# A change to a kernel

A Trainium2 kernel in raw Bass for eight cores. Each change is traced through the code before it is run; then its result is given, and at the end why.

## The inputs

From the reference program:

~~~python
D_MODEL = 1024
BATCH = 8
SEQ = 2048
DEPTH = 1
DEC_BATCH = 32
DEC_SEQ = 16
S5_GROUP = 16
S5_GROUPS = 32
S5_WIDTH = S5_GROUP * S5_GROUPS
S5_STATE = 64
LRU_WIDTH = D_MODEL
LRU_HEADS = 16
LRU_HEAD_DIM = LRU_WIDTH // LRU_HEADS
LRU_C = 8.0
CONV_W = 4
IN_COLS = 2 * S5_WIDTH + 2 * LRU_WIDTH + 2 * D_MODEL
EPS = 1e-6
DT_MIN = 1e-3
DT_MAX = 1e-1
def setup_inputs(seed: int = 0) -> dict:
    key = jax.random.key(seed)
    ks = jax.random.split(key, 32)
    f = jnp.float32
    nrm = lambda k, s, sc: sc * jax.random.normal(k, s, f)
    x_prompt = nrm(ks[0], (BATCH, SEQ, D_MODEL), 1.0)
    x_sample = nrm(ks[1], (DEC_BATCH, DEC_SEQ, D_MODEL), 1.0)
    state_s5 = nrm(ks[2], (DEPTH, DEC_BATCH, S5_GROUPS, S5_STATE, 2), 0.3)
    state_lru = nrm(ks[3], (DEPTH, DEC_BATCH, LRU_WIDTH), 0.5)
    state_conv = nrm(ks[4], (DEPTH, DEC_BATCH, CONV_W - 1, LRU_WIDTH), 1.0)
    ln_gain = 1.0 + nrm(ks[5], (DEPTH, D_MODEL), 0.05)
    w_in = nrm(ks[6], (DEPTH, D_MODEL, IN_COLS), D_MODEL ** -0.5)
    s5_lambda_re = -0.5 * jnp.exp(nrm(ks[7], (DEPTH, S5_GROUPS, S5_STATE), 0.05))
    s5_lambda_im = (math.pi * jnp.arange(S5_STATE, dtype=f)[None, None, :]
                    + nrm(ks[8], (DEPTH, S5_GROUPS, S5_STATE), 0.02))
    s5_log_dt = jax.random.uniform(ks[9], (DEPTH, S5_GROUPS), f,
                                   math.log(DT_MIN), math.log(DT_MAX))
    s5_b_re = nrm(ks[10], (DEPTH, S5_GROUPS, S5_STATE, S5_GROUP), (2.0 * S5_GROUP) ** -0.5)
    s5_b_im = nrm(ks[11], (DEPTH, S5_GROUPS, S5_STATE, S5_GROUP), (2.0 * S5_GROUP) ** -0.5)
    s5_c_re = nrm(ks[12], (DEPTH, S5_GROUPS, S5_GROUP, S5_STATE), S5_STATE ** -0.5)
    s5_c_im = nrm(ks[13], (DEPTH, S5_GROUPS, S5_GROUP, S5_STATE), S5_STATE ** -0.5)
    s5_d = nrm(ks[14], (DEPTH, S5_GROUPS, S5_GROUP), 1.0)
    w_glu = nrm(ks[15], (DEPTH, S5_WIDTH, S5_WIDTH), S5_WIDTH ** -0.5)
    b_glu = nrm(ks[16], (DEPTH, S5_WIDTH), 0.01)
    conv_w = nrm(ks[17], (DEPTH, CONV_W, LRU_WIDTH), CONV_W ** -0.5)
    conv_b = nrm(ks[18], (DEPTH, LRU_WIDTH), 0.01)
    lru_wa = nrm(ks[19], (DEPTH, LRU_HEADS, LRU_HEAD_DIM, LRU_HEAD_DIM), LRU_HEAD_DIM ** -0.5)
    lru_ba = nrm(ks[20], (DEPTH, LRU_HEADS, LRU_HEAD_DIM), 0.01)
    lru_wx = nrm(ks[21], (DEPTH, LRU_HEADS, LRU_HEAD_DIM, LRU_HEAD_DIM), LRU_HEAD_DIM ** -0.5)
    lru_bx = nrm(ks[22], (DEPTH, LRU_HEADS, LRU_HEAD_DIM), 0.01)
    a_c = jax.random.uniform(ks[23], (DEPTH, LRU_WIDTH), f, 0.9, 0.999)
    a_base = a_c ** (1.0 / LRU_C)
    lru_lambda = jnp.log(a_base) - jnp.log1p(-a_base)
    w_pa = nrm(ks[24], (DEPTH, S5_WIDTH, D_MODEL), S5_WIDTH ** -0.5)
    w_pb = nrm(ks[25], (DEPTH, LRU_WIDTH, D_MODEL), LRU_WIDTH ** -0.5)
    w_out = nrm(ks[26], (DEPTH, D_MODEL, D_MODEL), D_MODEL ** -0.5)
    final_gain = 1.0 + nrm(ks[27], (D_MODEL,), 0.05)
    return {'x_prompt': x_prompt, 'x_sample': x_sample, 'state_s5': state_s5,
            'state_lru': state_lru, 'state_conv': state_conv, 'ln_gain': ln_gain,
            'w_in': w_in, 's5_lambda_re': s5_lambda_re, 's5_lambda_im': s5_lambda_im,
            's5_log_dt': s5_log_dt, 's5_b_re': s5_b_re, 's5_b_im': s5_b_im,
            's5_c_re': s5_c_re, 's5_c_im': s5_c_im, 's5_d': s5_d, 'w_glu': w_glu,
            'b_glu': b_glu, 'conv_w': conv_w, 'conv_b': conv_b, 'lru_wa': lru_wa,
            'lru_ba': lru_ba, 'lru_wx': lru_wx, 'lru_bx': lru_bx, 'lru_lambda': lru_lambda,
            'w_pa': w_pa, 'w_pb': w_pb, 'w_out': w_out, 'final_gain': final_gain}
~~~

## The kernel

This version passes the check below. Parts that the changes do not touch are left out, as marked.

~~~python
import numpy as np
import concourse.bass as bass
import concourse.mybir as mybir
from concourse.bass_utils import run_bass_kernel_spmd
F32 = mybir.dt.float32
BF16 = mybir.dt.bfloat16
I32 = mybir.dt.int32
AF = mybir.ActivationFunctionType
ALU = mybir.AluOpType
NCORES = 8
D = 1024
NTOK = 2048 + 64
NT, HB, NU = 704, 352, 3
NC = NT // 8
NPC = 80
NBLK, NPAIR = 17, 9
RING = 8
NXR = 12
PAD, GB = 4, 358
NG = 2 * NT + 2 * GB
NCP = NC
TWO_PI = float(2 * np.pi)
KZ, KC, K1, K8, NK = 0, 8, 8, 15, 16
FV_CW, FV_CB, FV_BA, FV_BX, FV_LAM, FV_BG, FV_LNG, NFV = 0, 32, 40, 48, 56, 64, 68, 76
class Arena:
    def __init__(self, ap, off=0):
        self.ap = ap
        self.off = off
    def take(self, shape, dt=F32):
        n = int(np.prod(shape[1:]))
        words = (n + 1) // 2 if dt == BF16 else n
        assert self.off + words <= self.ap.shape[1], (self.off, words, self.ap.shape)
        v = self.ap[:, self.off:self.off + words]
        self.off += words
        if dt != F32:
            v = v.bitcast(dt)
        if len(shape) == 3:
            v = v.rearrange("p (a b) -> p a b", b=shape[2])
        elif len(shape) == 4:
            v = v.rearrange("p (a b c) -> p a b c", b=shape[2], c=shape[3])
        return v
class Chain:
    def __init__(self, eng, sem):
        self.eng, self.sem, self.n, self.prior = eng, sem, 0, None
    def ready(self):
        if self.prior is not None:
            self.eng.wait_ge(*self.prior)
        return self.eng
    def put(self, ins, sem=None):
        if sem is None:
            self.n += 1
            ins.then_inc(self.sem, 1)
            self.prior = (self.sem, self.n)
        else:
            ins.then_inc(sem, 1)
            self.prior = (sem, 1)
ZBS = 13
ZCS = (0, 1, 1, 1, 1, 2, 2, 3, 0)
GLU_Z = {(0, 2): (0, 0), (1, 2): (1, 0)}
GLU_REC = {1: (0, 1), 2: (1, 1), 3: (0, 2), 4: (1, 2)}
def zb_at(stage, a, b):
    for n in range(a, b):
        yield stage, n // 3, n % 3
def zcs_of(j):
    a = ZBS + sum(ZCS[:j])
    return zb_at("zc", a, a + ZCS[j])
def glu_of(j):
    if j in GLU_REC:
        yield ("glu",) + GLU_REC[j]
# ... lines 70 to 197 left out
FRONT = ("norm", "ua", "za", "zb", "ub", "merge", "out")
COLS = {"ua": 0, "za": 4, "ub": 8, "zb": 16, "ga": 24, "gb": 32, "pa": 40, "pb": 48}
# ... lines 200 to 217 left out
def build_program():
    nc = bass.Bass("TRN2", target_bir_lowering=False)
    def din(name, shape, dt=F32):
        return nc.dram_tensor(name, list(shape), dt, kind="ExternalInput").ap()
    def dout(name, shape, dt=F32):
        return nc.dram_tensor(name, list(shape), dt, kind="ExternalOutput").ap()
    def dmid(name, shape, dt):
        return nc.dram_tensor(name, list(shape), dt, kind="Internal").ap()
    def sb(name, shape, dt=F32):
        return nc.alloc_sbuf_tensor(name, list(shape), dt).ap()
    def sem(name):
        return nc.alloc_semaphore(name)
# ... lines 230 to 257 left out
    ybz_w = sb("ybz_w", [128, 8448])
    gz_w = sb("gz_w", [128, 4224])
    ring = [sb(f"ring{i}", [128, 1024], BF16) for i in range(RING)]
    wab_w = sb("wab_w", [128, 1024])
# ... lines 262 to 274 left out
    R = sb("R", [128, 24512])
    slot = [nc.alloc_psum_tensor(f"slot{i}", [128, 1024], F32).ap() for i in range(4)]
    szb = ybz_w.bitcast(BF16).rearrange("p (j t) -> p j t", j=8)
    sza = gz_w.bitcast(BF16).rearrange("p (j t) -> p j t", j=4)
    wa_bd = wab_w[:, 0:512].bitcast(BF16).rearrange("p (a b) -> p a b", b=128)
    wx_bd = wab_w[:, 512:1024].bitcast(BF16).rearrange("p (a b) -> p a b", b=128)
    w_glu = glu_w.bitcast(BF16).rearrange("p (a b) -> p a b", b=512)
    A = Arena(R)
# ... lines 283 to 292 left out
    BcT = A.take([128, 16, 2, 128], BF16)
    Cc2 = A.take([128, 16, 2, 128], BF16)
    sga = [R[:, off:off + 1056].bitcast(BF16) for off in [4224 + 1056 * k for k in range(4)] + [1056 * k for k in range(4)]]
    A = Arena(R, T_off)
# ... lines 297 to 299 left out
    A = Arena(R, T_off)
    ma = [A.take([128, NT]) for _ in range(2)]
    mb = [A.take([128, NT]) for _ in range(2)]
    sgb = [A.take([128, NT], BF16) for _ in range(2)]
    mT = A.take([128, 8, NTOK], BF16)
    xr = [A.take([128, D]) for _ in range(3)]
    fg = A.take([128, D])
    xr += [glu_w, wab_w] + [R[:, 1056 * k:1056 * k + D] for k in range(3)] + [gz_w[:, D * k:D * k + D] for k in range(4)]
    w_out = R[:, 4224:4224 + 4096].bitcast(BF16).rearrange("p (a b) -> p a b", b=1024)
    junkB = ybz_w[:, 0:512].bitcast(BF16)
    xt = [R[:, 2816 + 1024 * i:2816 + 1024 * i + 1024] for i in range(4)]
    ln = wab_w
    b2 = glu_w[:, 0:512].rearrange("p (r a b) -> p r a b", r=2, b=16)
    c2 = glu_w[:, 512:1024].rearrange("p (r a b) -> p r a b", r=2, b=16)
    Gz = [ybz_w[:, 2048 * r:2048 * r + 2048].rearrange("p (a b c) -> p a b c", a=16, b=8) for r in range(2)]
    A = Arena(ybz_w, 4224)
    junk = [A.take([128, D], BF16) for _ in range(2)]
    TA, TB = (A.take([128, 8, 8, 16]) for _ in range(2))
    dmask = A.take([128, 512])
    Kv = TA.rearrange("p a b c -> p (a b c)")[:, 0:256].bitcast(BF16)
    A = Arena(R[:, T_off:T_end])
    PWre, PWim = (A.take([128, 16, NK]) for _ in range(2))
    Bre, Bim = (A.take([128, 16, 16]) for _ in range(2))
    xsb = [A.take([128, D], BF16) for _ in range(8)]
    A = Arena(R[:, K_off:])
    KA, KG, MAG = (A.take([128, 16, NK]) for _ in range(3))
    pNI = A.take([128, 16, NK], I32)
    pNF, pHS, PC, PS_, FRK = (A.take([128, 16, NK]) for _ in range(5))
    tb = A.take([128, 16, 16])
    CHT = A.take([128, 16, NC])
    cNI, FRC, cHS = CS.bitcast(I32), CC, CC
    A = Arena(small)
    prm = A.take([128, 3, 16])
    kvec = A.take([128, NK])
    cvec = A.take([128, NC])
    dt_, are, angt, nr, t1, t2, den, cre, cim, FRK8 = (A.take([128, 16]) for _ in range(10))
    yv, av, xv, zv, z2, pv = (A.take([128, 8]) for _ in range(6))
    lam_re, lam_im, logdt = prm[:, 0, :], prm[:, 1, :], prm[:, 2, :]
    ncim = sb("ncim", [128, 16, 16])
    tmpR, tmpI = small[:, 0:40].rearrange("p (a b) -> p a b", b=5), small[:, 40:80].rearrange("p (a b) -> p a b", b=5)
    front, side, wl = tables()
    place = {key: n for n, key in enumerate(wl)}
    def bc_last(ap2, n):
        return ap2.unsqueeze(2).broadcast_to([128, ap2.shape[1], n])
    def bc_mid(ap2, n):
        return ap2.unsqueeze(1).broadcast_to([128, n, ap2.shape[1]])
    def grp(ap4, two, gi):
        return ap4[two * 64:two * 64 + 64, gi, :, :].rearrange("p a b -> p (a b)")
    def rows_of(b):
        return min(128, NTOK - 128 * b), 128 * b
    def fs(key):
        return slot[front[key] % 2]
    def ss(key):
        return slot[2 + side[key] % 2]
    def halves(ps):
        return ps.rearrange("p (b x) -> p b x", b=2)[:, :, 0:HB]
    def two(ap):
        return ap.rearrange("p (b x) -> p b x", b=2)
    def unit(ap, u):
        return ap[:, NT * u:NT * u + NT]
    def wide(u):
        return HB if u < 2 else GB
    def tap_in(key, u, w):
        return fs(key).rearrange("p (b x) -> p b x", b=2)[:, :, 1 + w:1 + w + wide(u)]
    def sample_v(key):
        return fs(key)[:, 798:874].rearrange("p (s l) -> p s l", l=19)
    def part(ap, u):
        return ap[:, NT * u:NT * u + 2 * wide(u)]
    def gaps(ap):
        return ap[:, 2048:NG].rearrange("p (s l) -> p s l", l=19)
    def gated(key, u):
        return ss(key).rearrange("p (b x) -> p b x", b=2)[:, :, 0:wide(u)]
    s_fvl = sem("fvl")
    s_par, s_ln, s_small, s_mid = (sem(n) for n in ("par", "lnl", "smalls", "mid"))
    s_glw, s_wab = sem("glw"), sem("wab")
    s_vs, s_dt, s_ka, s_mag, s_fr, s_hs, s_ch, s_hs2, s_av, s_xv, s_r8 = (
        sem(n) for n in ("vs", "dt", "ka", "mag", "fr", "hs", "ch", "hs2", "avd", "xvd", "r8d"))
    s_pw, s_gz, s_bce, s_c2, s_nc, s_kv, s_te = (
        sem(n) for n in ("pw", "gz", "bce", "c2d", "ncd", "kvd", "te"))
    s_id = sem("idl")
    s_xl = [sem(f"xl{i}") for i in range(4)]
    s_sq, s_sd, s_rcp, s_xb, s_hT, s_pad = (sem(n) for n in ("sq", "sd", "rcp", "xb", "hTd", "pad"))
    s_f, s_s = sem("f"), sem("s")
    s_wd = [sem(f"wd{i}") for i in range(RING)]
    s_ua, s_za, s_zb, s_ga = (sem(n) for n in ("uad", "zad", "zbd", "gad"))
    s_du = [sem(f"du{u}") for u in range(NU)]
    s_u8 = [sem(f"u8{u}") for u in range(NU)]
    s_dy = [sem(f"dy{u}") for u in range(NU)]
    s_ya = [sem(f"ya{u}") for u in range(NU)]
    s_zd, s_z1, s_v, s_spf, s_sp, s_ge, s_gsg, s_gtm, s_yg = (
        sem(n) for n in ("zd", "z1", "v", "spf", "spd", "ge", "gsgd", "gtmd", "yg"))
    s_ub, s_hp, s_cv, s_xcb, s_r, s_i, s_a2, s_a, s_q, s_g1, s_gg, s_gap, s_scan, s_yb, s_hst = (
        sem(n) for n in ("ubd", "hp", "cv", "xcbd", "r", "i", "a2d", "a", "q", "g1", "ggd", "gapd", "scan", "ybd", "hstd"))
    s_tgb, s_ma, s_mb, s_mT, s_wo, s_fg = (sem(n) for n in ("tgb", "mad", "mbd", "mTd", "wo", "fgd"))
    s_xr = [sem(f"xr{i}") for i in range(NXR)]
    s_yst = [sem(f"yst{i}") for i in range(NXR)]
    s_ra, s_sqB, s_sdB, s_rcB, s_fin, s_out = (sem(n) for n in ("ra", "sqB", "sdB", "rcB", "fin", "outs"))
    fdone, sdone = [], []
    for stage, k, u in plan():
# ... lines 399 to 435 left out
        def xrload(b):
            n, r0 = rows_of(b)
            e.dma_start(out=xr[b % NXR][0:n, :], in_=x_all[r0:r0 + n, :]).then_inc(s_xr[b % NXR], 16)
        def xload(b):
            n, r0 = rows_of(b)
            if b >= 4:
                e.wait_ge(s_xb, b - 3)
            e.dma_start(out=xt[b % 4][0:n, :], in_=x_all[r0:r0 + n, :]).then_inc(s_xl[b % 4], 16)
# ... lines 444 to 493 left out
    def pe(e):
        def bank_ab(key):
            f = front[key]
            if f >= 2:
                e.wait_ge(*fdone[f - 2])
            return fs(key)
        def bank_cd(key):
            s = side[key]
            if s >= 2:
                e.wait_ge(*sdone[s - 2])
            return ss(key)
        def chunk(name, k, u):
            n = place[name, k]
            if u == 0:
                e.wait_ge(s_wd[n % RING], 16 * (n // RING + 1))
            return ring[n % RING].rearrange("p (a b) -> p a b", b=128)
        def win(name, k, u, out):
            w = chunk(name, k, u)
            t0 = PAD + NT * u
            for h in range(2):
                for kk in range(8):
                    m = e.matmul(out[:, 512 * h:512 * h + HB], lhsT=w[:, kk, :], rhs=hT[:, kk, t0:t0 + HB], start=kk == 0, stop=kk == 7)
                t0 += HB
            return m
        e.wait_ge(s_id, 16)
        e.wait_ge(s_pad, 3)
        for stage, k, u in plan():
# ... lines 521 to 560 left out
            elif stage == "kv":
                psv = bank_cd((stage, k, u, 0)).rearrange("p (w x) -> p w x", w=2)
                e.wait_ge(s_nc, 1)
                for gp in range(16):
                    for w in range(2):
# ... lines 566 to 592 left out
            elif stage == "y":
                if u == 0:
                    e.wait_ge(s_te, 8)
                    e.wait_ge(s_c2, 4)
                e.wait_ge(s_sp, 2 * u + k + 1)
                for q in range(2):
                    psv = bank_cd((stage, k, u, q)).rearrange("p (b x) -> p b x", b=2)[:, :, 0:HB].rearrange("p b (g c) -> p b g c", g=4)
                    i = 2 * k + q
                    for term in range(3):
                        for gl in range(4):
                            for w in range(2):
                                g = 8 * i + 2 * gl + w
                                gp, h = 4 * i + gl, slice(64 * w, 64 * w + 64)
                                if term == 0:
                                    m = e.matmul(psv[:, w, gl, :], lhsT=Toep[:, 16 * w + gp, :], rhs=U8[u][:, g % 8, g // 8, :], start=gl == 0, stop=False)
                                else:
                                    m = e.matmul(psv[:, w, gl, :], lhsT=Cc2[h, gp, term - 1, :], rhs=Sp[k][term - 1][h, 4 * q + gl, :], start=False, stop=term == 2 and gl == 3)
                    m.then_inc(s_s, 1)
            elif stage == "glu":
# ... lines 612 to 622 left out
            elif stage in ("gr", "gi"):
                if n3 == 0:
                    e.wait_ge(s_wab, 32)
                e.wait_ge(s_xcb, n3 + 1)
                w = wa_bd if stage == "gr" else wx_bd
                out = bank_cd((stage, k, u, 0))
                for h in range(2):
# ... lines 630 to 665 left out
    def act(e):
        e.dma_start(out=prm, in_=s5prm_h).then_inc(s_par, 16)
        e.dma_start(out=kvec, in_=kvec_h).then_inc(s_par, 16)
        e.dma_start(out=fvec, in_=fvec_h).then_inc(s_fvl, 16)
        e.dma_start(out=b2, in_=s5b_h).then_inc(s_small, 16)
        e.dma_start(out=c2, in_=s5c_h).then_inc(s_small, 16)
        def squares(p):
            for b in range(2 * p, min(2 * p + 2, NBLK)):
                m, _ = rows_of(b)
                e.wait_ge(s_xl[b % 4], 16 * (b // 4 + 1))
                if b >= 2:
                    e.wait_ge(s_sq, b - 1)
                e.activation(out=junk[b % 2][0:m, :], in_=xt[b % 4][0:m, :], func=AF.Square, accum_out=statA[0:m, b % 4, 0:1]).then_inc(s_sq, 1)
        def roots(p):
            m, _ = rows_of(2 * p)
            st = statA[0:m, 2 * p % 4:2 * p % 4 + min(2, NBLK - 2 * p), :]
            e.wait_ge(s_sq, min(2 * p + 2, NBLK))
            e.activation(out=st[:, :, 1], in_=st[:, :, 0], func=AF.Sqrt, bias=1e-6, scale=1.0 / D).then_inc(s_sd, 1)
        e.wait_ge(s_par, 32)
        e.activation(out=dt_, in_=logdt, func=AF.Exp).then_inc(s_dt, 1)
        e.wait_ge(s_ka, 1)
        e.activation(out=MAG, in_=KA, func=AF.Exp).then_inc(s_mag, 1)
        e.wait_ge(s_av, 1)
        e.activation(out=xv, in_=av, func=AF.Exp, scale=-1.0).then_inc(s_xv, 1)
        squares(0)
        e.wait_ge(s_fr, 1)
        e.activation(out=PS_, in_=FRK, func=AF.Sin, scale=TWO_PI).then_inc(s_hs, 1)
        e.activation(out=pHS, in_=FRK, func=AF.Sin, scale=TWO_PI / 2).then_inc(s_hs, 1)
        roots(0)
        squares(1)
        roots(1)
        for stage, k, u in plan("act"):
            key = (stage, k, u)
            n = 3 * k + u
            if stage in ("ua", "za", "zb", "ub", "merge"):
                e.wait_ge(s_f, front[key] + 1)
            if stage == "norm":
                e.wait_ge(s_f, front[key] + 1)
                r0 = PAD + 256 * k
                psv = fs(key).bitcast(BF16).rearrange("p (b k t) -> p b k t", b=2, t=128)
                if k < NPAIR - 1:
                    e.copy(out=hT[:, :, r0:r0 + 256].rearrange("p k (b t) -> p b k t", b=2), in_=psv).then_inc(s_hT, 1)
                else:
                    e.copy(out=hT[:, :, r0:r0 + 64], in_=psv[:, 0, :, 0:64]).then_inc(s_hT, 1)
                if k + 2 < NPAIR:
                    squares(k + 2)
                    roots(k + 2)
                if k == 8:
                    e.wait_ge(s_ch, 1)
                    e.activation(out=CS, in_=FRC, func=AF.Sin, scale=TWO_PI).then_inc(s_hs2, 1)
                    e.wait_ge(s_hs2, 1)
                    e.activation(out=cHS, in_=FRC, func=AF.Sin, scale=TWO_PI / 2).then_inc(s_hs2, 1)
                    e.wait_ge(s_hs2, 2)
                    e.activation(out=cHS, in_=cHS, func=AF.Square).then_inc(s_hs2, 1)
                    e.wait_ge(s_hs2, 3)
                    e.activation(out=CC, in_=cHS, func=AF.Identity, scale=-2.0, bias=1.0).then_inc(s_hs2, 1)
                    e.wait_ge(s_r8, 1)
                    e.copy(out=R8T[:, :, 1:NC], in_=bc_last(R8, NC - 1)).then_inc(s_hs2, 1)
                    e.wait_ge(s_small, 32)
                    e.activation(out=ncim, in_=c2[:, 1, :, :], func=AF.Identity, scale=-1.0).then_inc(s_nc, 1)
            elif stage == "ua":
                if u == 2:
                    e.wait_ge(s_xb, NBLK)
                e.copy(out=ua[u][:, :, k, :].rearrange("p t (b c) -> p b t c", b=2),
                       in_=halves(fs(key)).rearrange("p b (c t) -> p b t c", t=8)).then_inc(s_ua, 1)
            elif stage == "za":
                e.activation(out=unit(sza[:, k, :], u).rearrange("p (t b c) -> p b t c", t=8, b=2),
                             in_=halves(fs(key)).rearrange("p b (c t) -> p b t c", t=8), func=AF.Silu).then_inc(s_za, 1)
            elif stage == "zb":
                if n == 0:
                    e.wait_ge(s_s, side["kv", 0, 0, 0] + 1)
                elif n == 12:
                    e.wait_ge(s_s, side["toep", 3, 0, 0] + 1)
                e.activation(out=two(unit(szb[:, k, :], u)), in_=halves(fs(key)), func=AF.Silu).then_inc(s_zb, 1)
            elif stage == "zc":
                e.wait_ge(s_s, side[stage, k, u, 0] + 1)
                e.activation(out=two(unit(szb[:, k, :], u)), in_=halves(ss((stage, k, u, 0))), func=AF.Silu).then_inc(s_zb, 1)
            elif stage == "bct":
                if k == 0:
                    e.wait_ge(s_ch, 1)
                e.wait_ge(s_s, side[stage, k, u, 0] + 1)
                e.copy(out=BcT[:, 4 * k:4 * k + 4, :, :].rearrange("p a r x -> p (a r x)"), in_=ss((stage, k, u, 0))).then_inc(s_bce, 1)
            elif stage == "toep":
                e.wait_ge(s_s, side[stage, k, u, 0] + 1)
                for h in range(2):
                    t = 2 * k + h
                    e.copy(out=Toep[:, :, 16 * t:16 * t + 16], in_=ss((stage, k, u, 0))[:, 512 * h:512 * h + 512].rearrange("p (g x) -> p g x", x=16)).then_inc(s_te, 1)
            elif stage == "y":
                for q in range(2):
                    e.wait_ge(s_s, side[stage, k, u, q] + 1)
                    psv = ss((stage, k, u, q)).rearrange("p (b x) -> p b x", b=2)[:, :, 0:HB].rearrange("p b (g c) -> p b g c", g=4)
                    e.activation(out=U8[u][:, :, 2 * k + q, :].rearrange("p (g w) c -> p w g c", w=2), in_=psv, func=AF.Gelu_apprx_tanh).then_inc(s_ge, 1)
            elif stage == "glu":
                for q in range(2):
                    b = 24 + 2 * k + q
                    e.wait_ge(s_s, side[stage, k, u, q] + 1)
                    g = halves(ss((stage, k, u, q)))
                    e.activation(out=g, in_=g, func=AF.Tanh, bias=hv[:, b:b + 1], scale=0.5).then_inc(s_gsg, 1)
            elif stage == "ub":
                s = k % 2
# ... lines 766 to 769 left out
                if u == 2:
                    e.copy(out=sample_v(key)[:, :, 0:3], in_=halo[:, k, 1:5, :]).then_inc(s_hp, 1)
                    e.wait_ge(s_hp, k + 1)
                m = e.activation(out=part(xc[s], u).rearrange("p (b x) -> p b x", b=2), in_=tap_in(key, u, 3), func=AF.Identity,
                                 scale=fvec[:, FV_CW + 4 * k + 3:FV_CW + 4 * k + 4], bias=fvec[:, FV_CB + k:FV_CB + k + 1])
                if u == 2:
                    e.copy(out=halo[:, k, 0, :], in_=fs(key)[:, 795:798])
                    m = e.copy(out=halo[:, k, 1:5, :], in_=sample_v(key)[:, :, 16:19])
                m.then_inc(s_ub, 1)
            elif stage in ("gr", "gi"):
# ... lines 780 to 782 left out
                if u == 0 and k >= 2:
                    e.wait_ge(s_yb, k - 1)
                    e.wait_ge(s_hst, k - 1)
                dst, b, done = (rb[s], k, s_r) if stage == "gr" else (ig[s], 8 + k, s_i)
                e.wait_ge(s_s, side[stage, k, u, 0] + 1)
                e.activation(out=part(dst, u).rearrange("p (b x) -> p b x", b=2), in_=gated((stage, k, u, 0), u), func=AF.Tanh, bias=hv[:, b:b + 1], scale=0.5).then_inc(done, 1)
            elif stage == "exp":
                e.wait_ge(s_r, 3 * k + 3)
                if k >= 1:
                    e.wait_ge(s_gg, k)
                e.activation(out=a2, in_=rb[k % 2], func=AF.Exp, scale=clam[:, k:k + 1], bias=clam[:, k:k + 1]).then_inc(s_a2, 1)
            elif stage == "sqrt":
                e.wait_ge(s_a2, k + 1)
                for v in range(NU if k == 7 else 1):
                    o = part(a2, v) if k == 7 else a2
                    e.activation(out=o, in_=o, func=AF.Sqrt, bias=0.25, scale=-0.25).then_inc(s_q, 1)
            elif stage == "decay":
                e.wait_ge(s_a2, k + 1)
                e.activation(out=rb[k % 2], in_=rb[k % 2], func=AF.Exp, scale=hv[:, 16 + k:17 + k], bias=hv[:, 16 + k:17 + k]).then_inc(s_a, 1)
            elif stage == "ga":
                if n == 0:
# ... lines 804 to 808 left out
                e.wait_ge(s_s, side[stage, k, u, 0] + 1)
                e.activation(out=two(unit(sga[k], u)), in_=halves(ss((stage, k, u, 0))), func=AF.Tanh, scale=0.5).then_inc(s_ga, 1)
            elif stage == "merge":
                if n == 0:
                    e.wait_ge(s_yb, 7)
                    e.wait_ge(s_hst, 7)
                if n >= 2:
                    e.wait_ge(s_mb, n - 1)
                e.activation(out=two(sgb[n % 2]), in_=halves(fs(key)), func=AF.Tanh, scale=0.5).then_inc(s_tgb, 1)
            elif stage == "out":
                m, _ = rows_of(k)
# ... lines 820 to 823 left out
                else:
                    e.wait_ge(s_sqB, k)
                e.activation(out=junkB[0:m, :], in_=xr[k % NXR][0:m, :], func=AF.Square, accum_out=st[:, 0:1]).then_inc(s_sqB, 1)
                e.wait_ge(s_sqB, k + 1)
                e.activation(out=st[:, 1:2], in_=st[:, 0:1], func=AF.Sqrt, bias=1e-6, scale=1.0 / D).then_inc(s_sdB, 1)
    def dve(e):
        c = Chain(e, s_vs)
        def tt(out, a, b, op, to=None):
            c.put(c.ready().tensor_tensor(out=out, in0=a, in1=b, op=op), to)
        def ts(out, a, s1, op0, s2=None, op1=None):
            if op1 is None:
                c.put(c.ready().tensor_scalar(out=out, in0=a, scalar1=s1, scalar2=None, op0=op0))
            else:
                c.put(c.ready().tensor_scalar(out=out, in0=a, scalar1=s1, scalar2=s2, op0=op0, op1=op1))
        def cp(out, a):
            c.put(c.ready().tensor_copy(out=out, in_=a))
        def norm(b):
            n, _ = rows_of(b)
            p = b // 2
            if b == 0:
                e.wait_ge(s_ln, 16)
            if b % 2 == 0:
                pair = statA[0:n, b % 4:b % 4 + min(2, NBLK - b), :]
                e.wait_ge(s_sd, p + 1)
                e.reciprocal(out=pair[:, :, 2], in_=pair[:, :, 1]).then_inc(s_rcp, 1)
                e.wait_ge(s_rcp, p + 1)
            if b >= 8:
                e.wait_ge(s_f, front["norm", p - 4, (p - 4) // 3] + 1)
            e.scalar_tensor_tensor(out=xsb[b % 8][0:n, :], in0=xt[b % 4][0:n, :], scalar=statA[0:n, b % 4, 2:3], in1=ln[0:n, :], op0=ALU.mult, op1=ALU.mult).then_inc(s_xb, 1)
        def family(half, k0, Xre, Xim):
            G = slice(8 * half, 8 * half + 8)
            def pw(p):
                return p[:, G, k0:k0 + 8].unsqueeze(3).broadcast_to([128, 8, 8, 16])
            def bb(x):
                return x[:, G, :].unsqueeze(2).broadcast_to([128, 8, 8, 16])
            tt(TA, pw(PWre), bb(Xre), ALU.mult)
            tt(TB, pw(PWim), bb(Xim), ALU.mult)
            yield G
            tt(TA, pw(PWre), bb(Xim), ALU.mult)
            tt(TB, pw(PWim), bb(Xre), ALU.mult)
            yield G
        def glu(k, u):
            yz = sza[:, :, NT * u:NT * u + NT]
            if k == 0:
                e.wait_ge(s_ya[u], 128)
                e.wait_ge(s_za, 4 * u + 4)
                e.tensor_tensor(out=yz.rearrange("p i (t c) -> p i t c", t=8), in0=ua[u].rearrange("p t i c -> p i t c"),
                                in1=yz.rearrange("p i (t c) -> p i t c", t=8), op=ALU.mult).then_inc(s_gtm, 1)
            e.wait_ge(s_gtm, u + 1)
            for q in range(2):
                e.wait_ge(s_gsg, 4 * u + 2 * k + q + 1)
                o = two(yz[:, 2 * k + q, :])
                e.scalar_tensor_tensor(out=o, in0=halves(ss(("glu", k, u, q))), scalar=1.0, in1=o, op0=ALU.add, op1=ALU.mult).then_inc(s_yg, 1)
        def finish(v):
            I, B = part(ig[1], v), part(rb[1], v)
# ... lines 879 to 886 left out
            if v == 2:
                e.tensor_copy(out=gaps(ig[1])[:, :, 2], in_=hst[:, 7, 1:5])
                e.memset(gaps(rb[1])[:, :, 2], 0.0).then_inc(s_gap, 1)
                e.wait_ge(s_gap, 8)
            first = hst[:, 7, 0:1] if v == 0 else rb[1][:, NT * v - 1:NT * v]
            if v > 0:
                e.wait_ge(s_scan, 7 + v)
# ... lines 894 to 898 left out
            if v == 2:
                Y = szb[:, 7, 2048:NTOK].rearrange("p (s l) -> p s l", l=16)
                m = e.tensor_tensor(out=Y, in0=gaps(rb[1])[:, :, 3:19], in1=Y, op=ALU.mult)
            m.then_inc(s_yb, 1)
        flat = lambda ap: ap.rearrange("p a b c -> p a (b c)")
        e.memset(hT[:, :, 0:PAD], 0.0).then_inc(s_pad, 1)
        e.memset(identp[:, 128:240], 0.0).then_inc(s_pad, 1)
# ... lines 906 to 909 left out
        ts(angt, angt, 1.0 / TWO_PI, ALU.mult)
        tt(KA, bc_last(are, NK), bc_mid(kvec, 16), ALU.mult, to=s_ka)
        lamv = fvec[:, FV_LAM:FV_LAM + 8]
        e.wait_ge(s_fvl, 16)
        ts(yv, lamv, -1.0, ALU.mult)
        tt(av, yv, lamv, ALU.max, to=s_av)
        tt(KG, bc_last(angt, NK), bc_mid(kvec, 16), ALU.mult)
        cp(pNI, KG)
        cp(pNF, pNI)
        tt(FRK, KG, pNF, ALU.subtract, to=s_fr)
        cp(FRK8, FRK[:, :, K8])
        tt(nr, lam_re, lam_re, ALU.mult)
        tt(t2, lam_im, lam_im, ALU.mult)
        tt(den, nr, t2, ALU.add)
        c.put(c.ready().reciprocal(out=den, in_=den))
        e.wait_ge(s_xv, 1)
        ts(zv, xv, 2.0, ALU.add)
        c.put(c.ready().reciprocal(out=zv, in_=zv))
        tt(zv, zv, xv, ALU.mult)
        tt(z2, zv, zv, ALU.mult)
        ts(pv, z2, 1.0 / 11, ALU.mult, 1.0 / 9, ALU.add)
        for cst in (1.0 / 7, 1.0 / 5, 1.0 / 3, 1.0):
            tt(pv, pv, z2, ALU.mult)
            ts(pv, pv, cst, ALU.add)
        tt(pv, pv, zv, ALU.mult)
        ts(yv, yv, 0.0, ALU.max)
        c.put(c.ready().scalar_tensor_tensor(out=pv, in0=pv, scalar=2.0, in1=yv, op0=ALU.mult, op1=ALU.add))
        ts(clam, pv, -8.0, ALU.mult)
        ts(hv[:, 0:8], fvec[:, FV_BA:FV_BA + 8], 0.5, ALU.mult)
        ts(hv[:, 8:16], fvec[:, FV_BX:FV_BX + 8], 0.5, ALU.mult)
        ts(hv[:, 16:24], clam, 0.5, ALU.mult)
        ts(hv[:, 24:28], fvec[:, FV_BG:FV_BG + 4], 0.5, ALU.mult)
        norm(0)
        e.wait_ge(s_mag, 1)
        c.put(c.ready().tensor_copy(out=R8, in_=MAG[:, :, K8]), s_r8)
        e.wait_ge(s_hs, 2)
        tt(PWim, MAG, PS_, ALU.mult)
        tt(pHS, pHS, pHS, ALU.mult)
        ts(PC, pHS, -2.0, ALU.mult, 1.0, ALU.add)
        tt(PWre, MAG, PC, ALU.mult)
        norm(1)
        lbim = PWim[:, :, K1]
        ts(nr, PWre[:, :, K1], -1.0, ALU.add)
        tt(t1, nr, lam_re, ALU.mult)
        tt(t2, lbim, lam_im, ALU.mult)
        tt(t1, t1, t2, ALU.add)
        norm(2)
        tt(cre, t1, den, ALU.mult)
        tt(t1, lbim, lam_re, ALU.mult)
        tt(t2, nr, lam_im, ALU.mult)
        tt(t1, t1, t2, ALU.subtract)
        tt(cim, t1, den, ALU.mult)
        norm(3)
        e.wait_ge(s_small, 32)
        bre, bim = b2[:, 0, :, :], b2[:, 1, :, :]
        tt(Bre, bc_last(cre, 16), bre, ALU.mult)
        tt(tb, bc_last(cim, 16), bim, ALU.mult)
        tt(Bre, Bre, tb, ALU.subtract)
        norm(4)
        tt(Bim, bc_last(cre, 16), bim, ALU.mult)
# ... lines 970 to 973 left out
        tt(CHT, bc_last(FRK8, NC), bc_mid(cvec, 16), ALU.mult)
        norm(6)
        cp(cNI, CHT)
        cp(FRC, cNI)
        norm(7)
        tt(FRC, CHT, FRC, ALU.subtract, to=s_ch)
        for half in range(2):
            norm(8 + 4 * half)
            for r, G in enumerate(family(half, KZ, Bre, Bim)):
                m = c.ready().tensor_tensor(out=flat(Gz[r][:, G]), in0=flat(TA), in1=flat(TB), op=ALU.add if r else ALU.subtract)
                if r:
                    m.then_inc(s_gz, 1)
                    c.prior = (s_gz, half + 1)
                else:
                    c.put(m)
                norm(9 + 4 * half + r)
            norm(11 + 4 * half)
        norm(16)
        for half in range(2):
            for r, G in enumerate(family(half, KC, c2[:, 0, :, :], c2[:, 1, :, :])):
                o = Cc2[:, G, r, :]
                if r == 0:
                    m = c.ready().tensor_tensor(out=o, in0=flat(TA), in1=flat(TB), op=ALU.subtract)
                else:
                    m = c.ready().scalar_tensor_tensor(out=o, in0=flat(TA), scalar=-1.0, in1=flat(TB), op0=ALU.mult, op1=ALU.subtract)
                m.then_inc(s_c2, 1)
                c.prior = (s_c2, 2 * half + r + 1)
        c.ready()
        e.wait_ge(s_hs2, 5)
        for stage, k, u in plan():
            key = (stage, k, u)
            n = 3 * k + u
            if stage == "kv":
                e.wait_ge(s_s, side["kv", 0, 0, 0] + 1)
                e.wait_ge(s_mid, 96)
                for w in range(2):
                    psv = ss(("kv", 0, 0, 0)).rearrange("p (w x) -> p w x", w=2)[:, w, 0:256]
                    e.tensor_tensor(out=Kv[:, 256 * w:256 * w + 256], in0=psv, in1=dmask[:, 256 * w:256 * w + 256], op=ALU.add).then_inc(s_kv, 1)
            elif stage == "z":
                v = 2 * u + k
                G = slice(8 * k, 8 * k + 8)
                cc, cs, r8 = CC[:, G, :], CS[:, G, :], R8T[:, G, :]
                fl = lambda ap: ap.rearrange("p a c -> p (a c)")
                if v > 0:
                    e.wait_ge(s_sp, v)
                if v == 0:
                    e.wait_ge(s_f, front["norm", 8, 2] + 1)
                if v == 4:
                    for tab in (CC, CS):
                        e.tensor_copy(out=tab[:, :, 80:88].rearrange("p a (s c) -> p a s c", c=2), in_=tab[:, :, 0:2].unsqueeze(2).broadcast_to([128, 16, 4, 2])).then_inc(s_vs, 1)
                    e.memset(R8T[:, :, 80:88:2], 0.0).then_inc(s_vs, 1)
                    e.wait_ge(s_vs, c.n + 3)
                nf = 1 if u < 2 else 5
                for q in range(2):
                    sl = slice(4 * q, 4 * q + 4)
                    psv = ss((stage, k, u, q)).rearrange("p (b x) -> p b x", b=2)[:, :, 0:HB].rearrange("p b (g r c) -> p b g r c", g=2, r=2)
                    four = lambda ap: ap[:, sl, :].rearrange("p (b g) c -> p b g c", b=2)
                    e.wait_ge(s_s, side[stage, k, u, q] + 1)
                    e.tensor_tensor(out=four(ZR), in0=psv[:, :, :, 0, :], in1=four(cc), op=ALU.mult)
                    e.tensor_tensor(out=four(S1), in0=psv[:, :, :, 1, :], in1=four(cs), op=ALU.mult)
                    e.tensor_tensor(out=four(ZI), in0=psv[:, :, :, 1, :], in1=four(cc), op=ALU.mult)
                    e.tensor_tensor(out=four(S2), in0=psv[:, :, :, 0, :], in1=four(cs), op=ALU.mult).then_inc(s_zd, 1)
                r8b = R8[:, G].unsqueeze(2).broadcast_to([128, 8, nf])
                e.tensor_tensor(out=tmpR[:, :, 0:nf], in0=s5st[:, 0, G, 0:nf], in1=r8b, op=ALU.mult)
                e.tensor_tensor(out=tmpI[:, :, 0:nf], in0=s5st[:, 1, G, 0:nf], in1=r8b, op=ALU.mult).then_inc(s_v, 1)
                e.wait_ge(s_zd, 2 * v + 2)
                e.tensor_tensor(out=ZR, in0=ZR, in1=S1, op=ALU.add)
                e.tensor_tensor(out=ZI, in0=ZI, in1=S2, op=ALU.subtract).then_inc(s_z1, 1)
                e.wait_ge(s_v, 5 * v + 1)
                e.wait_ge(s_z1, v + 1)
# ... lines 1044 to 1052 left out
                e.tensor_tensor(out=S2, in0=WI, in1=cs, op=ALU.mult)
                e.tensor_tensor(out=S1, in0=WR, in1=cc, op=ALU.mult)
                e.tensor_tensor(out=ZI, in0=WR, in1=cs, op=ALU.mult)
                e.tensor_tensor(out=ZR, in0=WI, in1=cc, op=ALU.mult).then_inc(s_v, 1)
                e.wait_ge(s_v, 5 * v + 5)
                if (k, u) in GLU_Z:
                    glu(*GLU_Z[k, u])
                if v > 1:
                    e.wait_ge(s_s, side["y", k, u - 1, 1] + 1)
                e.tensor_tensor(out=Sp[k][0][:, :, 1:NC], in0=S1[:, :, 0:NC - 1], in1=S2[:, :, 0:NC - 1], op=ALU.subtract).then_inc(s_vs, 1)
                e.tensor_tensor(out=Sp[k][1][:, :, 1:NC], in0=ZR[:, :, 0:NC - 1], in1=ZI[:, :, 0:NC - 1], op=ALU.add).then_inc(s_vs, 1)
                c.n += 2 if v != 4 else 5
                e.wait_ge(s_vs, c.n)
                for r in range(2):
# ... lines 1067 to 1070 left out
                e.wait_ge(s_spf, v + 1)
                last = slice(NC - 1, NC) if u < 2 else slice(NPC - 1, NPC)
                e.tensor_tensor(out=s5st[:, 0, G, 0:1], in0=S1[:, :, last], in1=S2[:, :, last], op=ALU.subtract)
                m = e.tensor_tensor(out=s5st[:, 1, G, 0:1], in0=ZR[:, :, last], in1=ZI[:, :, last], op=ALU.add)
                if u == 2:
                    e.tensor_tensor(out=s5st[:, 0, G, 1:5], in0=S1[:, :, 81:88:2], in1=S2[:, :, 81:88:2], op=ALU.subtract)
                    m = e.tensor_tensor(out=s5st[:, 1, G, 1:5], in0=ZR[:, :, 81:88:2], in1=ZI[:, :, 81:88:2], op=ALU.add)
                m.then_inc(s_sp, 1)
            elif stage == "rec" and k == 8:
                finish(u)
            elif stage == "rec":
# ... lines 1082 to 1084 left out
                def tap(v, w):
                    if w == 0:
                        e.wait_ge(s_ub, 3 * k + v + 1)
                    else:
                        e.wait_ge(s_cv, 9 * k + 3 * v + w)
                    o = part(xc[sn], v).rearrange("p (b x) -> p b x", b=2)
                    e.scalar_tensor_tensor(out=o, in0=tap_in(("ub", k, v), v, w), scalar=cw[w], in1=o, op0=ALU.mult, op1=ALU.add).then_inc(s_cv, 1)
                def cast(v):
                    m = 3 * k + v
                    if m == 0:
                        e.wait_ge(s_s, side["y", 1, 2, 1] + 1)
                    if m >= 2:
                        was = (m - 2) // 3, (m - 2) % 3, 0
                        e.wait_ge(s_s, max(side[("gr",) + was], side[("gi",) + was]) + 1)
                    e.wait_ge(s_cv, 3 * m + 3)
                    e.tensor_copy(out=xcb[m % 2][:, 0:2 * wide(v)], in_=part(xc[sn], v)).then_inc(s_xcb, 1)
# ... lines 1101 to 1125 left out
                if old:
# ... lines 1127 to 1131 left out
                    Y = szb[:, j, 2048:NTOK].rearrange("p (s l) -> p s l", l=16)
                    e.tensor_tensor(out=Y, in0=gaps(rb[so])[:, :, 3:19], in1=Y, op=ALU.mult).then_inc(s_yb, 1)
            elif stage == "merge":
# ... lines 1135 to 1145 left out
                for h in range(2):
                    nat = lambda ap: two(ap)[:, h, :].rearrange("p (c t) -> p c t", t=8)
                    m = e.scalar_tensor_tensor(out=nat(ma[b]), in0=nat(unit(sga[k], u)), scalar=1.0,
                                               in1=halves(ss((stage, k, u, 0)))[:, h, :].rearrange("p (t c) -> p c t", t=8), op0=ALU.add, op1=ALU.mult)
# ... lines 1150 to 1156 left out
            elif stage == "out":
                m, _ = rows_of(k)
                st = statB[0:m, k % NXR, :]
                X = xr[k % NXR][0:m, :]
# ... lines 1161 to 1169 left out
    def pool(e):
        src = {"ua": 0, "za": 4, "ub": 8, "zb": 16, "ga": 24, "gb": 32}
        def load(n):
            name, k = wl[n]
            if n >= RING:
                was, kw = wl[n - RING]
                if was in ("pa", "pb"):
                    e.wait_ge(s_s, side["merge", kw, 2, 0 if was == "pa" else 1] + 1)
                else:
                    if was == "ga" or was == "zb" and (was, kw, 2) not in front:
                        e.wait_ge(s_s, side["zc" if was == "zb" else was, kw, 2, 0] + 1)
                    else:
                        e.wait_ge(s_f, front["merge" if was == "gb" else was, kw, 2] + 1)
            if name == "pa":
                e.dma_start(out=ring[n % RING][:, 0:512], in_=w_pa_h[k]).then_inc(s_wd[n % RING], 16)
            elif name == "pb":
                e.dma_start(out=ring[n % RING], in_=w_pb_h[k]).then_inc(s_wd[n % RING], 16)
            else:
                e.dma_start(out=ring[n % RING], in_=w_in_h[src[name] + k]).then_inc(s_wd[n % RING], 16)
        e.dma_start(out=identp[:, 0:128], in_=ident_h).then_inc(s_id, 16)
        for n in range(4):
            load(n)
        e.dma_start(out=ident, in_=ident_h).then_inc(s_mid, 16)
        e.dma_start(out=cvec, in_=cvec_h).then_inc(s_mid, 16)
        e.dma_start(out=dmask, in_=dmask_h).then_inc(s_mid, 16)
        e.dma_start(out=hst, in_=st_h_h).then_inc(s_mid, 16)
        e.dma_start(out=halo, in_=st_halo_h).then_inc(s_mid, 16)
        e.dma_start(out=s5st, in_=st_s5_h).then_inc(s_mid, 16)
        e.wait_ge(s_xb, 12)
        for n in range(4, RING):
            load(n)
        for stage, k, u in plan():
            n = 3 * k + u
            for name in {"zc": ("zb",), "merge": ("gb", "pa", "pb")}.get(stage, (stage,)):
                if u == 2 and name in COLS and place[name, k] + RING < len(wl):
                    load(place[name, k] + RING)
            if stage == "merge" and u == 2 and k == 3:
                e.wait_ge(s_ma, 12)
                for kk in range(8):
                    e.dma_start(out=w_out[:, kk, :], in_=w_out_h[:, kk, :]).then_inc(s_wo, 16)
            if stage == "z" and u == 1 and k == 0:
                e.wait_ge(s_c2, 4)
                e.wait_ge(s_kv, 2)
                e.dma_start(out=w_glu, in_=w_glu_h).then_inc(s_glw, 16)
                e.wait_ge(s_xb, NBLK)
                e.dma_start(out=wa_bd, in_=wa_h).then_inc(s_wab, 16)
                e.dma_start(out=wx_bd, in_=wx_h).then_inc(s_wab, 16)
            elif stage == "rec" and k > 0 and u == 0:
                e.wait_ge(s_scan, k if k < 8 else 10)
                e.tensor_copy(out=hst[:, k - 1, 0:1], in_=rb[(k - 1) % 2][:, 2047:2048])
                e.tensor_copy(out=hst[:, k - 1, 1:5], in_=gaps(rb[(k - 1) % 2])[:, :, 18]).then_inc(s_hst, 1)
# ... lines 1221 to 1227 left out
_CACHE = {}
def _host_layout(inp, core):
    f = np.float32
    g = lambda k: np.asarray(inp[k], dtype=f)
    b0 = 4 * core
    d = {}
    d["x_all"] = np.ascontiguousarray(np.concatenate([g("x_prompt")[core], g("x_sample")[b0:b0 + 4].reshape(64, D)], axis=0))
    return d
def _shared_layout(inp):
    f = np.float32
    g = lambda k: np.asarray(inp[k], dtype=f)
    d = {}
    w_in = g("w_in")[0]
    d["w_in_h"] = np.ascontiguousarray(w_in.reshape(8, 128, 40, 128).transpose(2, 1, 0, 3).reshape(40, 128, 1024))
    fm = lambda w, kc: np.ascontiguousarray(w.reshape(kc, 128, w.shape[1]).transpose(1, 0, 2))
    d["w_glu_h"] = fm(g("w_glu")[0], 4)
    fc = lambda w, kc: np.ascontiguousarray(w.reshape(kc, 128, 8, 128).transpose(2, 1, 0, 3).reshape(8, 128, kc * 128))
    d["w_pa_h"] = fc(g("w_pa")[0], 4)
    d["w_pb_h"] = fc(g("w_pb")[0], 8)
    d["w_out_h"] = fm(g("w_out")[0], 8)
    for nm, src in (("wa_h", "lru_wa"), ("wx_h", "lru_wx")):
# ... lines 1249 to 1253 left out
        d[nm] = bd
    vecf = lambda v: np.ascontiguousarray(v.reshape(-1, 128).T)
    fv = np.zeros((128, NFV), f)
    cw = g("conv_w")[0]
# ... lines 1258 to 1264 left out
    d["fvec_h"] = fv
    d["ln_h"] = np.ascontiguousarray(np.broadcast_to(g("ln_gain")[0][None, :], (128, D)))
    d["fg_h"] = np.ascontiguousarray(np.broadcast_to(g("final_gain")[None, :], (128, D)))
    def gp_layout(a):
        sh = a.shape[2:]
        a = a.reshape(16, 2, 64, *sh)
        perm = (1, 2, 0) + tuple(range(3, 3 + len(sh)))
        return np.ascontiguousarray(a.transpose(*perm).reshape(128, 16, *sh))
    lam_re, lam_im = g("s5_lambda_re")[0], g("s5_lambda_im")[0]
    logdt = np.broadcast_to(g("s5_log_dt")[0][:, None], (32, 64))
    d["s5prm_h"] = np.ascontiguousarray(np.stack([gp_layout(lam_re), gp_layout(lam_im), gp_layout(np.ascontiguousarray(logdt))], axis=1))
    d["s5b_h"] = np.ascontiguousarray(np.stack([gp_layout(g("s5_b_re")[0]), gp_layout(g("s5_b_im")[0])], axis=1))
    cT = lambda c: gp_layout(np.ascontiguousarray(c.transpose(0, 2, 1)))
    d["s5c_h"] = np.ascontiguousarray(np.stack([cT(g("s5_c_re")[0]), cT(g("s5_c_im")[0])], axis=1))
    dd = g("s5_d")[0].reshape(16, 2, 16)
# ... lines 1280 to 1305 left out
def kernel(**inputs):
# ... lines 1307 to 1317 left out
    R = res.results
# ... lines 1319 to 1321 left out
    def s5_out(o, idx):
        a = o[:, :, :, idx].reshape(2, 64, 2, 16, len(idx))
        return a.transpose(4, 3, 0, 1, 2).reshape(len(idx), 32, 64, 2)
    def h_out(o, idx):
        return o[:, :, idx].transpose(2, 1, 0).reshape(len(idx), D)
    def c_out(o, idx):
        return o[:, :, idx, :].transpose(2, 3, 1, 0).reshape(len(idx), 3, D)
# ... lines 1329 to 1337 left out
~~~

## The check

Each version is built for the chip and then run in the instruction-level simulator with its race detector on. The run must end, and the outputs must be finite and agree with the reference within bounds. A version can fail by a data race, a semaphore race, a deadlock, NaN or inf, wrong values, a read of memory that it has not written, or a refusal by the build. The simulator fills memory that was never written with NaN and refuses most reads of bytes that still belong to an earlier tile.

## Change 1, to the kernel above

~~~diff
--- before.py
+++ after.py
@@ -316,6 +316,7 @@
     junk = [A.take([128, D], BF16) for _ in range(2)]
     TA, TB = (A.take([128, 8, 8, 16]) for _ in range(2))
     dmask = A.take([128, 512])
+    QA, QB = (gz_w[:, 1024 * i:1024 * i + 1024].rearrange("p (a b c) -> p a b c", a=8, b=8) for i in range(2))
     Kv = TA.rearrange("p a b c -> p (a b c)")[:, 0:256].bitcast(BF16)
     A = Arena(R[:, T_off:T_end])
     PWre, PWim = (A.take([128, 16, NK]) for _ in range(2))
@@ -369,7 +370,7 @@
         return ap[:, 2048:NG].rearrange("p (s l) -> p s l", l=19)
     def gated(key, u):
         return ss(key).rearrange("p (b x) -> p b x", b=2)[:, :, 0:wide(u)]
-    s_fvl = sem("fvl")
+    s_fvl, s_cf = sem("fvl"), sem("cfam")
     s_par, s_ln, s_small, s_mid = (sem(n) for n in ("par", "lnl", "smalls", "mid"))
     s_glw, s_wab = sem("glw"), sem("wab")
     s_vs, s_dt, s_ka, s_mag, s_fr, s_hs, s_ch, s_hs2, s_av, s_xv, s_r8 = (
@@ -687,6 +688,8 @@
         e.activation(out=MAG, in_=KA, func=AF.Exp).then_inc(s_mag, 1)
         e.wait_ge(s_av, 1)
         e.activation(out=xv, in_=av, func=AF.Exp, scale=-1.0).then_inc(s_xv, 1)
+        e.wait_ge(s_small, 32)
+        e.activation(out=ncim, in_=c2[:, 1, :, :], func=AF.Identity, scale=-1.0).then_inc(s_nc, 1)
         squares(0)
         e.wait_ge(s_fr, 1)
         e.activation(out=PS_, in_=FRK, func=AF.Sin, scale=TWO_PI).then_inc(s_hs, 1)
@@ -710,7 +713,7 @@
                 if k + 2 < NPAIR:
                     squares(k + 2)
                     roots(k + 2)
-                if k == 8:
+                if k == 7:
                     e.wait_ge(s_ch, 1)
                     e.activation(out=CS, in_=FRC, func=AF.Sin, scale=TWO_PI).then_inc(s_hs2, 1)
                     e.wait_ge(s_hs2, 1)
@@ -721,14 +724,14 @@
                     e.activation(out=CC, in_=cHS, func=AF.Identity, scale=-2.0, bias=1.0).then_inc(s_hs2, 1)
                     e.wait_ge(s_r8, 1)
                     e.copy(out=R8T[:, :, 1:NC], in_=bc_last(R8, NC - 1)).then_inc(s_hs2, 1)
-                    e.wait_ge(s_small, 32)
-                    e.activation(out=ncim, in_=c2[:, 1, :, :], func=AF.Identity, scale=-1.0).then_inc(s_nc, 1)
             elif stage == "ua":
                 if u == 2:
                     e.wait_ge(s_xb, NBLK)
                 e.copy(out=ua[u][:, :, k, :].rearrange("p t (b c) -> p b t c", b=2),
                        in_=halves(fs(key)).rearrange("p b (c t) -> p b t c", t=8)).then_inc(s_ua, 1)
             elif stage == "za":
+                if n == 0:
+                    e.wait_ge(s_c2, 4)
                 e.activation(out=unit(sza[:, k, :], u).rearrange("p (t b c) -> p b t c", t=8, b=2),
                              in_=halves(fs(key)).rearrange("p b (c t) -> p b t c", t=8), func=AF.Silu).then_inc(s_za, 1)
             elif stage == "zb":
@@ -946,7 +949,7 @@
         tt(PWim, MAG, PS_, ALU.mult)
         tt(pHS, pHS, pHS, ALU.mult)
         ts(PC, pHS, -2.0, ALU.mult, 1.0, ALU.add)
-        tt(PWre, MAG, PC, ALU.mult)
+        tt(PWre, MAG, PC, ALU.mult, to=s_pw)
         norm(1)
         lbim = PWim[:, :, K1]
         ts(nr, PWre[:, :, K1], -1.0, ALU.add)
@@ -989,15 +992,6 @@
                 norm(9 + 4 * half + r)
             norm(11 + 4 * half)
         norm(16)
-        for half in range(2):
-            for r, G in enumerate(family(half, KC, c2[:, 0, :, :], c2[:, 1, :, :])):
-                o = Cc2[:, G, r, :]
-                if r == 0:
-                    m = c.ready().tensor_tensor(out=o, in0=flat(TA), in1=flat(TB), op=ALU.subtract)
-                else:
-                    m = c.ready().scalar_tensor_tensor(out=o, in0=flat(TA), scalar=-1.0, in1=flat(TB), op0=ALU.mult, op1=ALU.subtract)
-                m.then_inc(s_c2, 1)
-                c.prior = (s_c2, 2 * half + r + 1)
         c.ready()
         e.wait_ge(s_hs2, 5)
         for stage, k, u in plan():
@@ -1195,6 +1189,19 @@
         e.dma_start(out=hst, in_=st_h_h).then_inc(s_mid, 16)
         e.dma_start(out=halo, in_=st_halo_h).then_inc(s_mid, 16)
         e.dma_start(out=s5st, in_=st_s5_h).then_inc(s_mid, 16)
+        c = Chain(e, s_cf)
+        e.wait_ge(s_pw, 1)
+        e.wait_ge(s_nc, 1)
+        e.wait_ge(s_small, 32)
+        flat = lambda ap: ap.rearrange("p a b c -> p a (b c)")
+        for half in range(2):
+            G = slice(8 * half, 8 * half + 8)
+            for r, (cr, ci) in enumerate(((c2[:, 0, :, :], c2[:, 1, :, :]), (ncim, c2[:, 0, :, :]))):
+                for q, pw, cc in ((QA, PWre, cr), (QB, PWim, ci)):
+                    c.put(c.ready().tensor_tensor(out=q, in0=pw[:, G, KC:KC + 8].unsqueeze(3).broadcast_to([128, 8, 8, 16]),
+                                                  in1=cc[:, G, :].unsqueeze(2).broadcast_to([128, 8, 8, 16]), op=ALU.mult))
+                c.ready().tensor_tensor(out=Cc2[:, G, r, :], in0=flat(QA), in1=flat(QB), op=ALU.subtract).then_inc(s_c2, 1)
+                c.prior = (s_c2, 2 * half + r + 1)
         e.wait_ge(s_xb, 12)
         for n in range(4, RING):
             load(n)
~~~

### Trace

1. The diff, hunk by hunk.
 - `QA, QB`: two fp32 views [128,8,8,16], words 0..2047 of `gz_w` (4224 words, also `sza`).
 - New semaphore `s_cf`.
 - ACT: the `ncim` activation and its `s_small` wait move before `squares(0)`.
 - ACT: the CS/CC/R8T block moves from norm k==8 to k==7.
 - ACT: za n==0 waits `s_c2` 4.
 - DVE: the `PWre` product increments `s_pw` instead of `s_vs`.
 - DVE: the Cc2 block is removed, with its `s_c2` increments and `c.prior`.
 - Pool: a chain on `s_cf` waits for `s_pw`, `s_nc` and `s_small`, then makes Cc2 with twelve `tensor_tensor`.

2. Does the arithmetic stay the same? The old r=0 was PWre·c_re − PWim·c_im, and the new pair (`c2[:,0]`, `c2[:,1]`) gives the same. The old r=1 was −(PWre·c_im) − PWim·c_re. The new one takes `cr = ncim = −c_im` and `ci = c_re`, so QA − QB = −PWre·c_im − PWim·c_re. The exponent slice is KC = 8..15 both times, and `flat` gives [128,8,128], the shape of `Cc2[:, G, r, :]`. Values agree.

3. Are the Pool operands legal? All are SBUF, with one partition dim and at most three free dims; fp32 goes in and fp32 or bf16 comes out. No PSUM is touched. The Q views need 2048 of 4224 words.

4. Pool chain by hand, half 0, r 0: QA increments `s_cf` to 1; QB waits 1 and increments to 2; the subtract waits 2 and sets `s_c2` to 1. At r 1, QA waits `s_c2` 1, so the subtract has finished reading QA and QB before they are rewritten. The counts then run `s_cf` 3, 4, `s_c2` 2; half 1 gives `s_cf` 5, 6, `s_c2` 3; finally `s_cf` 7, 8, `s_c2` 4. The Trainium skill says consecutive Pool instructions are not a barrier between Q7 cores; these waits supply the order. Only Pool now increments `s_c2`, and 4 remains the total that PE y, the `w_glu` load and za expect.

5. Are Pool's inputs complete? `tt(PWre, MAG, PC, ALU.mult, to=s_pw)` is issued after `c.ready()` on a later `s_vs` value than that of PWim, so `s_pw` 1 covers both. `Chain.put` sets prior to (`s_pw`, 1), and the next reader, `ts(nr, PWre[:, :, K1], ...)`, waits on it. `c.n` skips one value, in step with the missing `s_vs` increment, so later `c.n + 3` waits still match. `s_nc` 1 covers ncim and `s_small` 32 covers the b2 and c2 loads.

6. Could the new waits close a cycle? Pool waits for PWre, which needs `s_mag` and `s_hs` from ACT's opening lines. ACT reaches ncim after `s_av`, which DVE gives without Pool compute. `s_small` comes from DMAs that ACT issued itself. `cvec` and other `s_mid` loads are issued before the Pool chain. Ring chunks 0..3 are issued earlier too; 4..7 come later but depend on `s_xb` 12, which needs nothing from them. ACT's za wait needs only Pool's twelve operations. No cycle appears.

7. Early Sin block. At k==7 ACT waits `s_ch`, which DVE gives after `norm(7)`. `roots(8)`, needed by `norm(16)`, was issued at k==6, because k + 2 = 8 is below 9. FRC = CC and cNI = CS were written by DVE while xsb was live, so those two are apart from xsb. Pair 8 may still be in flight while R8T is written; R8T's address is in left-out lines, so its separation from xsb cannot be formed. The five `s_hs2` increments and DVE's wait for 5 are unchanged.

8. DVE after the removed block. `c.ready()` now waits (`s_gz`, 2). Kv aliases TA; the last reader of TA is the Gz operation of half 1, r 1, which that wait covers. dmask is separate from TA.

9. Who writes gz_w after Q? za evacuations write `sza`, and the first carries `e.wait_ge(s_c2, 4)` in ACT's in-order queue. The late xr views of `gz_w` come far behind. The new alias is closed provided n==0 is the first za in the plan, which is left out.

10. Who overwrites PWre and PWim? They sit at T_off, in the region later used for S5 work. DVE formerly waited `s_c2` 4 itself; now it does not. Its first z waits PE's z result, and PE's two-slot limits chain to ACT evacuations. If za 0 precedes those evacuations on ACT, the new wait orders the reads transitively. zb n==0 waits for kv and follows the first za work, which suggests it, but `plan` is left out.

11. Does Cc2's memory hold anything alive when Pool writes, earlier than DVE did? xt covers R words 2816..6911. T_off follows from sizes: the `T_off` arena of ma, mb, sgb, mT, three xr and fg is 1408 + 1408 + 704 + 8448 + 3072 + 1024 = 16064, and 24512 − 16064 = 8448 at most. The ua wait for `s_xb` fits a third ua unit over xt, with U8 behind, so Cc2 probably lies above xt.

12. The K_off arena is the harder question. It holds nine arrays of 256, tb of 256 and CHT of 1408: 3968 words. `bct` waits `s_ch` before writing BcT, which suggests that BcT shares words with it. If K_off equals BcT's start, Cc2 begins 2048 words on and covers FRK, tb and CHT; tb and CHT are written by DVE after `s_pw`, unordered with Pool. If K_off starts 2048 words lower, at a Toep of that size, the arena ends at BcT word 1920 and Cc2 is free. The defining lines, 283 to 292, are left out, so neither follows.

13. Forecast. The printed arithmetic, counts and scratch alias all close. The riskiest new access is Pool's early Cc2 write, with the lost DVE wait over PWre second; both would be data races if the hidden layout or plan went the wrong way. No printed line closes the first, and `e.wait_ge(s_c2, 4)` at za probably closes the second. A pass is narrowly expected.

Verdict before the run: it passes the check (chance of passing: 56 in 100).

### Result

The version failed with a data race.

~~~text
RaceCondition: Single-core race (core 0)
WRITE(R) without proper synchronization with prior op READ(R) which is Pool instruction #19, but this WRITE is only synchronized with Pool instructions through #4.
Prior Instruction I-6464 :  PL TensorTensor out=[dt.float32@gz_w_set:[[4224, 128], [1, 1024]]] in=[dt.float32@R_set+8456:[[24512, 128], [16, 8], [1, 8], [0, 16]], dt.float32@ncim_set:[[256, 128], [16, 8], [0, 8], [1, 16]]] op=AluOpType.mult  update:S[cfam]++1
[cut]
~~~

## Trying a fix

Step 10 found it. `R_set+8456` is T_off 8448 plus KC, so the unprotected read is Pool's half-0, r=1 product of `PWre` and `ncim`. Nothing orders the writer, likely DVE's first `z`, after it. DVE must again wait for `s_c2` 4 before its plan loop.

~~~diff
--- before.py
+++ after.py
@@ -994,4 +994,5 @@
         norm(16)
         c.ready()
+        e.wait_ge(s_c2, 4)
         e.wait_ge(s_hs2, 5)
         for stage, k, u in plan():
~~~

Before the change, every writer over `PWre` or `PWim` had to follow DVE's Cc2 block, so a wait at that spot covers them all. Pool's chain needs only `s_pw`, `s_nc` and `s_small`, all given earlier, so no cycle forms and no count moves. The remaining risk is a hidden overlap of early Cc2 with tb or CHT; those writes likely came before the reported one without a report, so a pass is expected. Chance of passing: 88 in 100.

The patched version passed the check.

The run confirms that ordering the DVE plan loop behind `s_c2` 4 removes the race and closes no cycle; it does not identify the writer, and the patched version was not run on a chip. The patch cures the fault. It would give up overlap between Pool's products and plan work of DVE ahead of the overwrite, if there is any. "DVE must again wait for `s_c2` 4 before its plan loop" is too strict: a wait anywhere that orders every later overwrite of `PWre` and `PWim` behind Pool's reads would do. The first `z` as writer was a guess at left-out lines.

## Why change 1 failed

The deciding rule comes from the message: a write needs a semaphore path from every earlier read of the same bytes on another engine. Before the change DVE read `PWre` and `PWim` itself, and `c.prior = (s_c2, 2 * half + r + 1)` made the `c.ready()` in front of its plan loop wait for the last Cc2 operation, which had itself waited for the last products.

The Trainium skill calls unsynchronised concurrent access a real hazard, so a chip could corrupt Cc2 if that write overtakes Pool. How often was not measured.

The trace in hindsight. Step 10 found the place and then let it go: "If za 0 precedes those evacuations on ACT, the new wait orders the reads transitively." That sentence is conditional, and the step did not establish its condition, since `plan` is left out. The message shows that no chain through ACT's first za ordered the reported write behind Pool's read.

The printed code gave the warning. Step 8 had already recorded that `c.ready()` now waits (`s_gz`, 2). At v == 0 the z stage's printed waits before its first writes are only for norm 8's PE result and the z matmuls, and `s_c2` 4 is awaited by ACT at za 0, by PE at y and by Pool before `w_glu`, but in no printed DVE line of the failing version.

Step 13's "probably closes the second" rests on the same unproved condition. It also ranked the early Cc2 write as the greater risk. That suspicion of step 12 is not borne out: the patched version leaves the write as early and passes the simulator's detector.

To carry over. When work moves from one engine to another, list every buffer the moved instructions read as well as write, and find a wait on the new engine's completion before each later overwrite of them and each later read of its results. A wait placed on a third engine counts only if its chain to the writer is shown.
